# A change to a kernel

A Trainium2 kernel in raw Bass. Each change is traced through the code before it is run; then its result is given, and at the end why.

## The inputs

From the reference program:

~~~python
D_MODEL = 1024
BATCH = 1
SEQ = 512
DEPTH = 2
HEAD_DIM = 64
SB_HEADS = 8
SB_WIDTH = SB_HEADS * HEAD_DIM
SB_BLOCK = 128
LRU_WIDTH = 512
LRU_BLOCKS = 8
LRU_BLOCK_DIM = LRU_WIDTH // LRU_BLOCKS
LRU_C = 8.0
CONV_WIDTH = 4
AB_IN_WIDTH = 3 * SB_WIDTH + 2 * LRU_WIDTH
AB_MIX_WIDTH = SB_WIDTH + LRU_WIDTH
SWA_HEADS = 16
SWA_KV_HEADS = 4
SWA_GROUP = SWA_HEADS // SWA_KV_HEADS
SWA_WINDOW = 128
C_IN_WIDTH = (SWA_HEADS + 2 * SWA_KV_HEADS) * HEAD_DIM
C_MIX_WIDTH = SWA_HEADS * HEAD_DIM
ROPE_THETA = 10000.0
N_EXPERTS = 16
N_GROUPS = 4
GROUP_SIZE = N_EXPERTS // N_GROUPS
TOP_K = 2
D_FF = 512
PLE_DIM = 256
N_EVEN = (DEPTH + 1) // 2
N_ODD = DEPTH // 2
DEEPNORM_ALPHA = (2 * DEPTH) ** 0.25
DEEPNORM_BETA = (8 * DEPTH) ** -0.25
LN_EPS = 1e-5
kernel_name = "hybrid_sb_lru_swa_grouped_moe_deepnorm"
~~~

The reference program's inputs, by name, type and shape:

~~~text
x: float32 [1, 512, 1024]
p: float32 [2, 1, 512, 256]
positions: int32 [1, 512]
w_in_ab: float32 [1, 1024, 2560]
w_out_ab: float32 [1, 1024, 1024]
conv_w: float32 [1, 4, 512]
conv_b: float32 [1, 512]
lru_w_r: float32 [1, 8, 64, 64]
lru_b_r: float32 [1, 512]
lru_w_i: float32 [1, 8, 64, 64]
lru_b_i: float32 [1, 512]
lru_lambda: float32 [1, 512]
w_qkv_c: float32 [1, 1024, 1536]
w_out_c: float32 [1, 1024, 1024]
sinks_c: float32 [1, 16]
ln_mix_g: float32 [2, 1024]
ln_mix_b: float32 [2, 1024]
ln_ffn_g: float32 [2, 1024]
ln_ffn_b: float32 [2, 1024]
w_router: float32 [1024, 16]
b_router: float32 [16]
exp_w_gate: float32 [2, 16, 1024, 512]
exp_w_up: float32 [2, 16, 1024, 512]
exp_w_down: float32 [2, 16, 512, 1024]
ple_w_proj: float32 [2, 256, 1024]
ple_w_gate: float32 [2, 1024, 1024]
ple_b_gate: float32 [2, 1024]
~~~

## The kernel

This version passes the check below. Parts that the changes do not touch are left out, as marked.

~~~python
import concourse.bass as bass
from concourse import mybir
from contextlib import ExitStack
F32 = mybir.dt.float32
BF16 = mybir.dt.bfloat16
I32 = mybir.dt.int32
ALU = mybir.AluOpType
ACT = mybir.ActivationFunctionType
AX = mybir.AxisListType
P = 128
D = 1024
S = 512
DEPTH = 2
NT = S // P
# ... lines 15 to 22 left out
NE, NG, GS = 16, 4, 4
# ... lines 24 to 45 left out
def trunk(nc, x, p, positions, w_in_ab, w_out_ab, conv_w, conv_b, lru_w_r, lru_b_r, lru_w_i,
# ... lines 47 to 49 left out
    with ExitStack() as ctx:
        def sb(name, shape, dt=F32):
            return ctx.enter_context(nc.sbuf_tensor(name, shape, dt))
        def sem(name):
            return ctx.enter_context(nc.semaphore(name))
        ring = sb("ring", [P, SLOTS * SLOT_W])
        x_tok = sb("x_tok", [P, NT, D])
        xT = sb("xT", [P, DC, S])
        vec_mix = sb("vec_mix", [P, 2, D])
# ... lines 59 to 72 left out
        stri_bf = sb("stri_bf", [P, P], BF16)
        ones_bf = sb("ones_bf", [P, P], BF16)
# ... lines 75 to 79 left out
        mask_bf = sb("mask_bf", [P, NT, NE], BF16)
# ... lines 81 to 84 left out
        mv = sb("mv", [P, NT, 2])
        lnp = sb("lnp", [P, NT, 4])
        sm = sb("sm", [P, 4, 24])
        bank = [ctx.enter_context(nc.psum_tensor(f"bank{i}", [P, 512], F32)) for i in range(8)]
        x_dram = [nc.dram_tensor(f"x_rows{i}", [S, D], F32).ap() for i in range(DEPTH)]
# ... lines 90 to 121 left out
        vec_ffn = wk(0, 2048).rearrange("p (k n) -> p k n", k=2)
# ... lines 123 to 135 left out
        rsel = route[:, 0:64].rearrange("p (t e) -> p t e", t=NT)
# ... lines 137 to 151 left out
        s_dve = sem("dve_step")
# ... lines 153 to 158 left out
        s_conv = sem("conv_ready")
        gate_full = sem("lru_gates_summed")
        gate_out = sem("lru_gates_read")
        s_T = sem("lru_tanh_ready")
        s_u2 = sem("lru_u2_ready")
        s_sq = sem("lru_root_ready")
        s_lru = sem("lru_ready")
        z_full = sem("z_summed")
        z_out = sem("z_copied")
        s_neg = sem("neg_abs_ready")
        s_ln1p = sem("log1p_ready")
        s_sp = sem("softplus_ready")
        s_spm = sem("softplus_masked")
        c_full = sem("after_summed")
        s_arg = sem("arg_ready")
        s_w = sem("w_ready")
        s_wm = sem("w_masked")
        y_full = sem("y_summed")
        y_out = sem("y_copied")
        op_full = sem("out_proj_summed")
# ... lines 179 to 187 stand in the diff
        s_lg = sem("logits_shifted")
        s_ex = sem("router_exp_ready")
        s_mask = sem("mask_ready")
        rk_full = sem("ranks_summed")
        s_onehot = sem("onehot_ready")
        id_full = sem("table_summed")
        s_idx = sem("table_ready")
        s_most = sem("most_ready")
        xe_full = [sem(f"xe_gathered{i}") for i in range(2)]
        xa_full = sem("xe_low_transposed")
        xa_out = sem("xe_low_copied")
        xb_full = sem("xe_high_transposed")
        xb_out = sem("xe_high_copied")
        g_full = sem("gate_summed")
        u_full = sem("up_summed")
        s_th = sem("tanh_ready")
        s_hg = sem("silu_ready")
        s_h = sem("hidden_ready")
        ht_full = sem("hidden_transposed")
        ht_out = sem("hidden_copied")
# ... lines 208 to 258 left out
        def _(sp):
            for t in range(NT):
                sp.dma_start(x_tok[:, t, :], x[0, t * P:(t + 1) * P, :]).then_inc(s_x[t], 16)
# ... lines 262 to 336 left out
        def _(pe):
            mm, tr = nc.tensor.matmul, nc.tensor.transpose
# ... lines 339 to 349 left out
            def turn_x(t):
                for a in range(2):
                    turn4(lambda k: x_tok[:, t, 4 * a + k::DC])
# ... lines 353 to 363 left out
            for n in range(20):
                kind, j = n // 4, n % 4
# ... lines 366 to 368 left out
                else:
                    w = weights(L_IN + kind)
                o = bank[2 + n % 4]
                wait(pe, proj_out, n - 3)
                for c in range(DC):
                    if kind < 4:
                        last = mm(o[:, :], w[:, c, j * P:(j + 1) * P], xT[:, c, :], start=c == 0, stop=c == DC - 1)
                    else:
                        last = mm(o[:, :], xT[:, c, j * P:(j + 1) * P], w[:, c, :], start=c == 0, stop=c == DC - 1)
                last.then_inc(proj_full, 1)
                if 8 <= n < 8 + LC:
# ... lines 380 to 384 left out
                    for k in range(2):
                        wait(pe, gate_out, 2 * c - 1 + k)
                        mm(bank[6 + k][:, :], w_bd[:, k, c, :], xc[:, c, :], start=True, stop=True).then_inc(gate_full, 1)
            def z_scores(h):
                r, c = HD * (h % 2), h // 2
                wait(pe, z_out, h)
                for kt in (0, 1, 3, 2):
                    o = SEG[kt]
                    b, o = bank[2 + o // 512], o % 512
                    last = mm(b[:, o:o + S - kt * P], kT[r:r + HD, c, kt * P:(kt + 1) * P], qT[r:r + HD, c, kt * P:S],
                              start=True, stop=True)
                last.then_inc(z_full, 1)
            def after_sums(h):
# ... lines 398 to 400 left out
                for kt in (0, 1, 3, 2):
                    b, o = bank[5 + SEG[kt] // 512], SEG[kt] % 512
                    for k2 in range(kt, NT):
                        width = S - k2 * P
                        last = mm(b[:, o + (k2 - kt) * P:o + (k2 - kt) * P + width],
# ... lines 406 to 408 left out
            def weigh(h):
                pe.wait_ge(s_wm, h + 1)
                wait(pe, y_out, h - 1)
                for qt in range(NT):
                    for kt in range(qt + 1):
                        o = SEG[kt] + (qt - kt) * P
                        last = mm(bank[h % 2][:, qt * HD:(qt + 1) * HD], zb[h % 3][:, o:o + P],
# ... lines 416 to 429 left out
            def out_proj(i, t):
                for n in range(2):
                    K = 8 * i + 2 * t + n
                    w = weights(L_OUT[i] + n)
                    wait(pe, op_out, K - 3)
                    for c in range(DC):
                        src = gr[:, c - 4, :] if i == 0 and c >= 4 else xT[:, c, :]
                        last = mm(bank[2 + K % 4][:, :], src[:, t * P:(t + 1) * P], w[:, c, :], start=c == 0, stop=c == DC - 1)
                    last.then_inc(op_full, 1)
            def turn_normed(i, kind, t):
                pe.wait_ge(s_xln, 4 * (2 * i + kind) + t + 1)
                turn_x(t)
            def logits(i, t):
                for c in range(DC):
                    last = mm(bank[6][:, t * NE:(t + 1) * NE], xT[:, c, t * P:(t + 1) * P], w_rt[:, c, :],
# ... lines 445 to 448 left out
                for t in range(NT + 2):
                    if t < NT:
                        out_proj(i, t)
                    if t >= 2:
                        xT_ready()
                        logits(i, t - 2)
                    if 1 <= t <= NT:
                        turn_normed(i, 0, t - 1)
            def table_sums(done, ready, value):
                pe.wait_ge(ready, value)
                for e in range(NE):
                    for t in range(NT):
                        last = mm(bank[4][:, 2 * e:2 * e + 2], onehot[t][:, e, :], tok_id[:, t, :], start=t == 0, stop=t == NT - 1)
                last.then_inc(done, 1)
            def router(i):
                pe.wait_ge(s_p, 16 * (i + 1))
                for b in range(2):
                    turn4(lambda k: p_tok[:, 2 * b + k % 2, (k // 2) * P:(k // 2 + 1) * P])
                pe.wait_ge(s_mask, i + 1)
                pe.wait_ge(tr_out, n_tr[0])
                for t in range(NT):
                    for t2 in range(t + 1):
                        mm(bank[3][:, t * NE:(t + 1) * NE], (stri_bf if t2 == t else ones_bf)[:, :], mask_bf[:, t2, :],
                           start=t2 == 0, stop=t2 == t)
                for t in range(NT):
                    last = mm(bank[3][:, NT * NE:(NT + 1) * NE], ones_bf[:, :], mask_bf[:, t, :], start=t == 0, stop=t == NT - 1)
                last.then_inc(rk_full, 1)
                table_sums(id_full, s_onehot, i + 1)
            def experts(i):
                N0 = NE * i
                L = L_MOE[i]
                def turn_xe(half, par, E):
                    b = bank[1 - half]
                    for k in range(4):
                        last = tr(b[:, k * P:(k + 1) * P], xe[par][:, 4 * half + k::DC], ident[:, :])
                    last.then_inc((xa_full, xb_full)[half], 1)
                def gate_up(par, E, n, j):
                    pe.wait_ge(xa_out, E + 1)
                    pe.wait_ge(xb_out, E + 1)
                    wait(pe, s_h, E - 1)
                    for k in range(2):
                        w = weights(n + k, j)
                        for c in range(DC):
                            last = mm(bank[2 + 2 * par + k][:, :], xeT[par][:, c, :], w[:, c, :], start=c == 0, stop=c == DC - 1)
                        last.then_inc((g_full, u_full)[k], 1)
                def turn_hidden(par, E):
                    pe.wait_ge(s_h, E + 1)
                    for k in range(FC):
                        last = tr(bank[0][:, k * P:(k + 1) * P], hh[par][:, k::FC], ident[:, :])
                    last.then_inc(ht_full, 1)
                def down(par, E, n, j, half):
# ... lines 500 to 504 left out
                    for c in range(FC):
                        last = mm(bank[6 + half][:, :], hT[par][:, c * P:(c + 1) * P], w[:, c, half * 512:(half + 1) * 512],
# ... lines 507 to 537 left out
            def window(i, w):
# ... lines 539 to 541 left out
                with pe.Fori(0, NE) as e:
# ... lines 543 to 551 left out
                    for k in range(2):
                        for c in range(DC):
                            last = mm(bank[2 + k][:, :], xeT[0][:, c, :], slot(own + k)[:, c * 512:(c + 1) * 512], start=c == 0, stop=c == DC - 1)
# ... lines 555 to 560 left out
                    for k in range(2):
                        for c in range(FC):
                            last = mm(bank[6 + k][:, :], hT[0][:, c * P:(c + 1) * P], slot(own + 2)[:, c * D + k * 512:c * D + (k + 1) * 512],
# ... lines 564 to 566 left out
            def ple_and_turn(i):
                def gate(t, n):
                    K = 8 * i + 2 * t + n
                    w = weights(L_PLE[i] + n)
                    wait(pe, s_pg, K - 3)
                    for c in range(DC):
                        last = mm(bank[2 + K % 4][:, :], xT[:, c, t * P:(t + 1) * P], w[:, c, :], start=c == 0, stop=c == DC - 1)
                    weights(L_PLE[i] + 2)
                    w = slot(L_PLE[i] + 2)[:, 0:2048].rearrange("p (c n) -> p c n", c=2)
                    wait(pe, s_pp, K - 1)
                    for c in range(2):
                        last = mm(bank[6 + n][:, :], pT[:, c, t * P:(t + 1) * P], w[:, c, n * 512:(n + 1) * 512],
# ... lines 579 to 593 left out
            def qkv():
                xT_ready()
                for t in range(NT + 1):
                    if t < NT:
                        for n in range(3):
                            K = 3 * t + n
                            w = weights(L_QKV + n)
                            wait(pe, qkv_out, K - 5)
                            for c in range(DC):
                                last = mm(bank[2 + K % 6][:, :], xT[:, c, t * P:(t + 1) * P], w[:, c, :], start=c == 0, stop=c == DC - 1)
# ... lines 604 to 608 left out
            def scores(u):
# ... lines 610 to 612 left out
                for g in (0, 2, 1, 3):
# ... lines 614 to 616 left out
                    last = mm(o, qT1[r:r + HD, h // 2, b * P:(b + 1) * P], kT1[r:r + HD, kv, lo:(b + 1) * P], start=True, stop=True)
                last.then_inc(sc_full, 1)
            def swa():
# ... lines 620 to 629 left out
                def weigh_v(u):
# ... lines 631 to 636 left out
                    for g in range(GRP):
                        for j in js:
                            last = mm(bank[6 + u % 2][:, g * HD:(g + 1) * HD], pT1[u % 2][:, j, g * P:(g + 1) * P],
# ... lines 640 to 672 left out
        def _(act):
            A = nc.scalar.activation
            n_tr, n_seq = [0], [0]
            def link(inst):
                inst.then_inc(s_act, 1)
                n_seq[0] += 1
                act.wait_ge(s_act, n_seq[0])
            def copy_out(dst, view="p (c s) -> p c s", **kw):
                n = n_tr[0]
                act.wait_ge(tr_full, n + 1)
                A(dst, bank[n % 2][:, :].rearrange(view, **kw), ACT.Copy).then_inc(tr_out, 1)
                n_tr[0] += 1
            def copy_x(t):
                for a in range(2):
                    copy_out(xT[:, 4 * a:4 * a + 4, t * P:(t + 1) * P], c=4)
# ... lines 688 to 691 left out
            act.dma_start(vec_mix[:, 0, :], ln_mix_g[0].partition_broadcast(P)).then_inc(s_vmix, 16)
            act.dma_start(vec_mix[:, 1, :], ln_mix_b[0].partition_broadcast(P)).then_inc(s_vmix, 16)
# ... lines 694 to 702 left out
            A(lru_p[:, 0:4, :], bank[0][:, 0:16].rearrange("p (k c) -> p k c", k=4), ACT.Copy)
            A(conv_p[:, :, :], bank[0][:, 16:32].rearrange("p (w c) -> p w c", w=4), ACT.Copy)
            A(route[:, 0:4], bank[0][:, 32:36], ACT.Copy).then_inc(tr_out, 1)
            n_tr[0] += 1
            for t in range(NT):
                copy_x(t)
            act.wait_ge(s_lrup, 1)
            A(lru_p[:, 5, :], lru_p[:, 5, :], ACT.Exp).then_inc(s_lrup, 1)
            act.wait_ge(s_ang, 2)
            A(cos_t[:, :, :], cos_t[:, :, :], ACT.Sin).then_inc(s_rope, 1)
            A(sin_t[:, 1, :, :], sin_t[:, 1, :, :], ACT.Sin).then_inc(s_rope, 1)
            for n in range(20):
                kind, j = n // 4, n % 4
                act.wait_ge(proj_full, n + 1)
                dst = ((xr, gr, qT, kT, v0)[kind])[:, j, :]
                A(dst, bank[2 + n % 4][:, :], ACT.Gelu_apprx_tanh if kind == 1 else ACT.Copy).then_inc(proj_out, 1)
                if n == 15:
                    act.wait_ge(s_u2, LC)
                    A(gi[:, :, :], gi[:, :, :], ACT.Sqrt, scale=-1.0).then_inc(s_sq, 1)
                if 9 <= n < 9 + LC:
# ... lines 723 to 727 left out
                    A(r_t, bank[6][:, :], ACT.Tanh, scale=0.5, bias=lru_p[:, 1, c:c + 1]).then_inc(gate_out, 1)
                    act.wait_ge(gate_full, 2 * c + 2)
                    A(gi[:, c, :], bank[7][:, :], ACT.Tanh, scale=0.5, bias=lru_p[:, 2, c:c + 1]).then_inc(gate_out, 1)
                    act.wait_ge(gate_out, 2 * c + 1)
                    A(r_t, r_t, ACT.Tanh, scale=lru_p[:, 4, c:c + 1], bias=lru_p[:, 4, c:c + 1]).then_inc(s_T, 1)
            def z_copy(h):
                act.wait_ge(z_full, h + 1)
                wait(act, y_full, h - 2)
                for b, (o, n) in enumerate(((0, 512), (512, 512), (1024, 256))):
                    last = A(zb[h % 3][:, o:o + n], bank[2 + b][:, 0:n], ACT.Copy, scale=HD ** -0.5)
                last.then_inc(z_out, 1)
            def log1p_exp(h):
                act.wait_ge(s_neg, h + 1)
                link(A(tb[h % 2], tb[h % 2], ACT.Exp))
                A(tb[h % 2], tb[h % 2], ACT.Ln, bias=1.0).then_inc(s_ln1p, 1)
            act.wait_ge(s_lru, 1)
            z_copy(0)
            log1p_exp(0)
            for h in range(SBH):
                if h + 1 < SBH:
                    z_copy(h + 1)
                    log1p_exp(h + 1)
                act.wait_ge(s_arg, h + 1)
# ... lines 751 to 767 stand in the diff
                act.dma_start(vec_ffn[:, 0, :], ln_ffn_g[i].partition_broadcast(P)).then_inc(s_vffn, 16)
                act.dma_start(vec_ffn[:, 1, :], ln_ffn_b[i].partition_broadcast(P)).then_inc(s_vffn, 16)
                act.dma_start(b_ple, ple_b_gate[i].partition_broadcast(P)).then_inc(s_vffn, 16)
                if i + 1 < DEPTH:
                    act.wait_ge(s_xln, 8 * i + 4)
                    act.dma_start(vec_mix[:, 0, :], ln_mix_g[i + 1].partition_broadcast(P)).then_inc(s_vmix, 16)
                    act.dma_start(vec_mix[:, 1, :], ln_mix_b[i + 1].partition_broadcast(P)).then_inc(s_vmix, 16)
            def router(i):
                act.wait_ge(s_lg, i + 1)
                A(r_probs, r_probs, ACT.Exp).then_inc(s_ex, 1)
                for b in range(2):
                    copy_out(pT[:, :, b * 256:(b + 1) * 256], c=2)
            def experts(i):
                N0 = NE * i
                def tanh(par, E):
                    act.wait_ge(g_full, E + 1)
                    wait(act, s_h, E - 1)
                    A(th[par], bank[2 + 2 * par][:, :], ACT.Tanh, scale=0.5).then_inc(s_th, 1)
                def xe_copy(half, par, E):
                    act.wait_ge((xa_full, xb_full)[half], E + 1)
                    A(xeT[par][:, 4 * half:4 * half + 4, :], bank[1 - half][:, :].rearrange("p (c s) -> p c s", c=4), ACT.Copy)\
                        .then_inc((xa_out, xb_out)[half], 1)
                def y_copy(half, par, E, wr):
# ... lines 791 to 793 left out
                    A(yy[par][:, half * 512:(half + 1) * 512], bank[6 + half][:, :], ACT.Copy).then_inc(ye_out, 1)
# ... lines 795 to 822 left out
            def window(i, w):
                step, written = ov[i, w][2:4]
                def expert(e, peeled):
# ... lines 826 to 828 left out
                    for k in range(2):
                        last = A(xeT[0][:, 4 * k:4 * k + 4, :], bank[k][:, :].rearrange("p (c s) -> p c s", c=4), ACT.Copy)
                    last.then_inc(step, 1)
                    before("tanh")
                    A(th[0], bank[2][:, :], ACT.Tanh, scale=0.5).then_inc(step, 1)
                    before("y_out")
                    if not peeled:
                        act.wait_ge(written, e * 16)
                    for k in range(2):
                        last = A(yy[0][:, k * 512:(k + 1) * 512], bank[6 + k][:, :], ACT.Copy)
                    last.then_inc(step, 1)
                    act.wait_ge(step, e * OV + at["y_out"])
                    dst = y_dram[i][w][0:P, :] if peeled else y_dram[i][w][bass.ds(e * P, P), :]
                    act.dma_start(dst, yy[0]).then_inc(written, 16)
                expert(0, True)
                with act.Fori(1, NE) as e:
                    expert(e, False)
                act.wait_ge(written, 16 * NE)
            def ple(i):
                def tanh(k):
                    act.wait_ge(s_pg, 8 * i + k + 1)
                    A(gt[k % 2], gt[k % 2], ACT.Tanh, scale=0.5).then_inc(s_pt, 1)
                def after(t):
                    if i + 1 < DEPTH:
                        copy_x(t)
# ... lines 854 to 872 stand in the diff
                for t in range(NT + 1):
                    if t < NT:
                        wait(act, s_rot, t - 1)
                        for n in range(3):
                            K = 3 * t + n
                            act.wait_ge(qkv_full, K + 1)
                            b = bank[2 + K % 6]
                            if n < 2:
                                A(raw[t % 2][:, n * 512:(n + 1) * 512], b[:, :], ACT.Copy).then_inc(qkv_out, 1)
                            else:
                                A(raw[t % 2][:, 1024:1280], b[:, 0:256], ACT.Copy)
                                A(v1[:, t, :], b[:, 256:512], ACT.Copy).then_inc(qkv_out, 1)
                    if t >= 1:
                        ts = slice((t - 1) * P, t * P)
                        copy_out(qT1[:, 0:4, ts], c=4)
                        copy_out(qT1[:, 4:8, ts], c=4)
                        copy_out(kT1[:, :, ts], c=4)
            def swa():
                def probs(u):
# ... lines 892 to 895 left out
                    for g in range(GRP):
                        A(sc[u % 3][:, g, lo:], sc[u % 3][:, g, lo:], ACT.Exp, bias=m[:, 4 + g:5 + g], accum_out=m[:, 8 + g:9 + g])
                    A(m[:, 12:16], m[:, 12:16], ACT.Exp).then_inc(s_pr, 1)
                probs(0)
                probs(1)
                for u in range(UNITS + 2):
                    if u < UNITS:
                        act.wait_ge(pt_full, u + 1)
                        wait(act, pv_full, u - 1)
                        if u >= SWA_KV:
                            A(pT1[u % 2][:, 0, :], bank[0][:, :], ACT.Copy).then_inc(pt_prev, 1)
                        A(pT1[u % 2][:, 1, :], bank[1][:, :], ACT.Copy).then_inc(pt_cur, 1)
                    if u + 2 < UNITS:
                        probs(u + 2)
                    if u >= 2 and (u - 2) % SWA_KV == SWA_KV - 1:
                        b = (u - 2) // SWA_KV
                        for a in range(2):
                            copy_out(xT[:, 4 * a:4 * a + 4, b * P:(b + 1) * P], c=4)
            for i in range(DEPTH):
# ... lines 915 to 921 stand in the diff
                overflow(act, i, window, y_wr)
                ple(i)
            act.wait_ge(s_out, 16 * NT)
        @block.vector
        def _(dve):
            V = nc.vector
            n_seq = [0]
            def link(inst):
                inst.then_inc(s_dve, 1)
                n_seq[0] += 1
                dve.wait_ge(s_dve, n_seq[0])
            dve.wait_ge(s_posn, 16)
            V.tensor_copy(rows[32:36, :], pos_row).then_inc(s_posf, 1)
            dve.wait_ge(tr_out, 1)
            nl, e, s, q, acc = (lru_p[:, k, :] for k in (3, 5, 6, 7, 4))
            link(V.tensor_scalar(nl, nl, -1.0, None, ALU.mult))
            link(V.scalar_tensor_tensor(e, nl, -1.0, nl, ALU.mult, ALU.min))
            V.tensor_scalar(lru_p[:, 1:3, :], lru_p[:, 1:3, :], 0.5, None, ALU.mult).then_inc(s_lrup, 1)
            dve.wait_ge(s_const, 2)
# ... lines 941 to 974 left out
            def decay(c):
# ... lines 976 to 981 left out
                V.scalar_tensor_tensor(gi[:, c, :], r_t, 2.0, r_t, ALU.subtract, ALU.mult).then_inc(s_u2, 1)
# ... lines 983 to 1003 left out
                    last = V.tensor_tensor(zb[h % 3][:, o:o + n], bank[5 + b][:, 0:n], zb[h % 3][:, o:o + n], ALU.add)
                last.then_inc(s_arg, 1)
            def y_copy(h):
                dve.wait_ge(y_full, h + 1)
                if h == 0:
                    dve.wait_ge(s_lru, 1)
                V.tensor_copy(y_sb[:, :, h * HD:(h + 1) * HD], bank[h % 2][:, 0:NT * HD].rearrange("p (t d) -> p t d", t=NT))\
                 .then_inc(y_out, 1)
            softplus(0)
            for h in range(SBH + 1):
                if h + 1 < SBH:
                    softplus(h + 1)
                if h < SBH:
                    argument(h)
                if h >= 1:
                    y_copy(h - 1)
            def ln_stats(i, kind, t):
                for k in range(2):
                    last = V.bn_stats(st[:, t, k, :], x_tok[:, t, k * 512:(k + 1) * 512])
# ... lines 1023 to 1034 stand in the diff
                    for n in range(2):
                        K = 8 * i + 2 * t + n
                        dve.wait_ge(op_full, K + 1)
                        xs = x_tok[:, t, n * 512:(n + 1) * 512]
# ... lines 1039 to 1046 stand in the diff
                    last = V.tensor_tensor(onehot[t], rwin[:, t, :].unsqueeze(2).to_broadcast([P, NE, P]),
                                           slots_bf[:, :].unsqueeze(1).to_broadcast([P, NE, P]), ALU.is_equal)
                return last
            def table(link=link):
                sums = bank[4][:, 0:2 * NE].rearrange("p (e k) -> p e k", k=2)
                link(V.tensor_copy(route[:, 192:224], bank[4][:, 0:2 * NE]))
                two = route[:, 192:224].rearrange("p (e k) -> p e k", k=2)
                return V.tensor_tensor(idx_i[:, :], two[:, :, 0], two[:, :, 1], ALU.add)
            def router(i):
                off = [14336 + 64]
                def tmp(n):
                    off[0] += n
                    return work[:, off[0] - n:off[0]]
                pr = r_probs
                te = pr.rearrange("p (t e) -> p t e", t=NT)
                gx = pr.rearrange("p (g x) -> p g x", x=GS)
                t1, c1, oh1, oh2, pr2, rk = (tmp(64) for _ in range(6))
                v3 = lambda a: a.rearrange("p (g x) -> p g x", x=GS)
                t3 = lambda a: a.rearrange("p (t e) -> p t e", t=NT)
                g1, g2, mk, gsum, geq, ohg, m1, m2 = (tmp(16) for _ in range(8))
# ... lines 1067 to 1070 left out
                def first_max(src3, mx, oh3, t3_, c3, mk_, n, key_):
                    link(V.tensor_reduce(mx, src3, AX.X, ALU.max))
                    link(V.tensor_tensor(t3_, src3, over(mx, n), ALU.is_equal))
                    link(V.tensor_tensor(c3, t3_, key_, ALU.mult))
                    link(V.tensor_reduce(mk_, c3, AX.X, ALU.max))
                    link(V.tensor_tensor(oh3, c3, over(mk_, n), ALU.is_equal))
                dve.wait_ge(lg_full, i + 1)
                link(V.tensor_tensor(te, bank[6][:, 0:NT * NE].rearrange("p (t e) -> p t e", t=NT),
                                     b_rt[:, :].unsqueeze(1).to_broadcast([P, NT, NE]), ALU.add))
                link(V.tensor_reduce(gm, te, AX.X, ALU.max))
                V.tensor_tensor(te, te, over(gm, NE), ALU.subtract).then_inc(s_lg, 1)
                dve.wait_ge(s_ex, i + 1)
                link(V.tensor_reduce(den, te, AX.X, ALU.add))
                link(V.reciprocal(den, den))
                link(V.tensor_tensor(te, te, over(den, NE), ALU.mult))
                first_max(gx, g1, v3(oh1), v3(t1), v3(c1), mk, GS, key)
                link(V.scalar_tensor_tensor(pr2, oh1, -4.0, pr, ALU.mult, ALU.add))
                first_max(v3(pr2), g2, v3(oh2), v3(t1), v3(c1), mk, GS, key)
                link(V.tensor_tensor(gsum, g1, g2, ALU.add))
                first_max(v3(gsum), gm, v3(ohg), v3(geq), v3(m1), p1, NG, key_g)
                V.tensor_tensor(v3(oh1), v3(oh1), over(ohg, GS), ALU.mult)
                V.tensor_tensor(m1, g1, ohg, ALU.mult)
                link(V.tensor_tensor(v3(oh2), v3(oh2), over(ohg, GS), ALU.mult))
# ... lines 1094 to 1114 stand in the diff
                    link(V.tensor_tensor(t1, t1, pr2, ALU.add))
                for k, oh in enumerate((oh1, oh2)):
                    link(V.tensor_tensor(pr2, t1, oh, ALU.mult))
                    link(V.tensor_reduce(p1, t3(pr2), AX.X, ALU.add))
                    link(V.tensor_copy(pos_i[:, 0, k, :], p1))
                    for w in range(1, WINDOWS):
                        link(V.tensor_scalar(p1, p1, float(-NE * P), None, ALU.add))
                        link(V.tensor_scalar(p2, p1, 0.0, float(8 * NE * P), ALU.is_lt, ALU.mult))
                        link(V.tensor_tensor(pos_i[:, w, k, :], p1, p2, ALU.add))
            def experts(i):
                N0 = NE * i
                def hT_copy(par, E):
                    dve.wait_ge(ht_full, E + 1)
                    V.tensor_copy(hT[par], bank[0][:, :]).then_inc(ht_out, 1)
                def hidden(par, E):
                    dve.wait_ge(s_th, E + 1)
                    V.scalar_tensor_tensor(th[par], th[par], 1.0, bank[2 + 2 * par][:, :], ALU.add, ALU.mult).then_inc(s_hg, 1)
                    dve.wait_ge(s_hg, E + 1)
                    dve.wait_ge(u_full, E + 1)
                    V.scalar_tensor_tensor(hh[par], th[par], 0.5, bank[3 + 2 * par][:, :], ALU.mult, ALU.mult).then_inc(s_h, 1)
# ... lines 1135 to 1143 left out
            def window(i, w):
# ... lines 1145 to 1150 left out
                    dve.wait_ge(own, 2)
                one_hots(w, link_1).then_inc(step, 1)
                dve.wait_ge(step, 2)
                table(link_2).then_inc(step, 1)
                with dve.Fori(0, NE) as e:
                    def before(name):
                        dve.wait_ge(step, e * OV + (at[name] - 1))
                    before("silu")
                    V.scalar_tensor_tensor(th[0], th[0], 1.0, bank[2][:, :], ALU.add, ALU.mult).then_inc(step, 1)
                    before("h")
                    V.scalar_tensor_tensor(hh[0], th[0], 0.5, bank[3][:, :], ALU.mult, ALU.mult).then_inc(step, 1)
                    before("hT_out")
                    V.tensor_copy(hT[0], bank[0][:, :]).then_inc(step, 1)
                dve.wait_ge(step, OV * NE + OV_ROUTE)
            def combine_and_ple(i):
                dve.wait_ge(s_vffn, 48 * (i + 1))
                def combine(t):
                    y = yg[t % 2]
                    dve.wait_ge(s_y1, NT * i + t + 1)
                    link(V.scalar_tensor_tensor(y[:, 0, :], y[:, 1, :], wgt[:, 1, t:t + 1], y[:, 0, :], ALU.mult, ALU.add))
# ... lines 1171 to 1178 stand in the diff
                    wait(dve, s_px, K - 1)
                    V.tensor_tensor(gt[n], bank[2 + K % 4][:, :], b_ple[:, n * 512:(n + 1) * 512], ALU.add).then_inc(s_pg, 1)
                def gated(t, n):
                    K = 8 * i + 2 * t + n
                    dve.wait_ge(s_pt, K + 1)
                    V.scalar_tensor_tensor(gt[n], gt[n], 1.0, bank[6 + n][:, :], ALU.add, ALU.mult).then_inc(s_pp, 1)
                    dve.wait_ge(s_pp, K + 1)
                    xs = x_tok[:, t, n * 512:(n + 1) * 512]
                    return V.scalar_tensor_tensor(xs, gt[n], 0.5, xs, ALU.mult, ALU.add).then_inc(s_px, 1)
                combine(0)
                combine(1)
                for t in range(NT):
                    biased(t, 0)
                    biased(t, 1)
                    gated(t, 0)
                    gated(t, 1)
                    if t + 2 < NT:
                        combine(t + 2)
            def qkv():
                dve.wait_ge(s_rope, 3)
# ... lines 1199 to 1213 left out
            def swa():
                def softmax_in(u):
# ... lines 1216 to 1226 left out
                    link(V.tensor_reduce(m[:, 0:4], s_[:, :, lo:], AX.X, ALU.max))
                    link(V.tensor_tensor(m[:, 0:4], m[:, 0:4], sinks[:, GRP * kv:GRP * (kv + 1)], ALU.max))
                    V.tensor_scalar(m[:, 4:8], m[:, 0:4], -1.0, None, ALU.mult)
                    V.tensor_tensor(m[:, 12:16], sinks[:, GRP * kv:GRP * (kv + 1)], m[:, 0:4], ALU.subtract).then_inc(s_nm, 1)
# ... lines 1231 to 1259 left out
        def _(pool):
            G = nc.gpsimd
            n_seq = [0]
            def link(inst):
                inst.then_inc(s_pool, 1)
                n_seq[0] += 1
                pool.wait_ge(s_pool, n_seq[0])
            def select(ap, op, fill, base, pattern, mult):
                return G.affine_select(out=ap, in_=ap, pattern=pattern, compare_op=op, fill=fill, base=base, channel_multiplier=mult)
            link(G.memset(ident[:, :], 0.0))
            select(ident[:, :], ALU.not_equal, 1.0, 0, [[-1, P]], 1).then_inc(s_ident, 1)
            G.memset(w_bd[:, :, :, :], 0.0).then_inc(s_const, 1)
            for f in range(32):
                last = G.memset(band[:, f:f + 1], 10000.0 ** (-f / 32))
            last.then_inc(s_const, 1)
            G.memset(neg_tri[:, :], -1.0)
            G.memset(neg_ones[:, :], -1.0)
            G.memset(stri_bf[:, :], 1.0)
            G.memset(ones_bf[:, :], 1.0)
            G.memset(mhalf[:, :], -0.5)
            for k in range(4):
                G.memset(key4[:, k:k + 1], float(4 - k))
            link(G.iota(slot_i, pattern=[[1, P]], base=0, channel_multiplier=0))
            link(G.tensor_copy(slots_bf[:, :], slot_i))
            link(G.iota(slot_i[:, 0:NE], pattern=[[P, NE]], base=0, channel_multiplier=0))
            link(G.tensor_copy(e_base[:, :], slot_i[:, 0:NE]))
            link(G.iota(slot_i[:, 0:NT], pattern=[[0, NT]], base=0, channel_multiplier=1))
            link(G.tensor_copy(tok_id[:, :, 0], slot_i[:, 0:NT]))
            link(G.iota(slot_i[:, 0:NT], pattern=[[P, NT]], base=0, channel_multiplier=0))
            link(G.tensor_copy(tok_id[:, :, 1], slot_i[:, 0:NT]))
            select(neg_tri[:, :], ALU.is_ge, 0.0, 0, [[-1, P]], 1)
            select(stri_bf[:, :], ALU.is_gt, 0.0, 0, [[1, P]], -1).then_inc(s_const, 1)
            pool.wait_ge(s_rope, 2)
            link(G.memset(band[:, :], 0.0))
            link(select(band[:, :], ALU.is_ge, NEG, P, [[-1, 2 * P]], 1))
            link(select(band[:, :], ALU.is_gt, NEG, 0, [[1, 2 * P]], -1))
            G.tensor_scalar(sin_t[:, 0, :, :], sin_t[:, 1, :, :], -1.0, None, ALU.mult).then_inc(s_rope, 1)
            def mask(t, done):
                for kt in range(NT):
                    last = select(t[:, SEG[kt]:SEG[kt] + P], ALU.is_gt, 0.0, 0, [[1, P]], -1)
                last.then_inc(done, 1)
            def softplus_mask(h):
                pool.wait_ge(s_sp, h + 1)
                mask(tb[h % 2], s_spm)
            softplus_mask(0)
            for h in range(SBH):
                if h + 1 < SBH:
# ... lines 1307 to 1318 stand in the diff
                N0 = NE * i
                pool.wait_ge(s_idx, i + 1)
                pool.wait_ge(s_xd, 64 * (i + 1))
                for e in range(NE):
                    if e >= 2:
                        pool.wait_ge(xb_full, N0 + e - 1)
                    gather(xe[e % 2], x_dram[i], idx_i[:, e:e + 1], xe_full[e % 2])
            def window(i, w):
                _, loaded, step = ov[i, w][:3]
                for e in range(NE):
                    pool.wait_ge(step, OV * e + OV_ROUTE)
                    gather(xe[0], x_dram[i], idx_i[:, e:e + 1], ov[i, w][6])
                pool.wait_ge(step, OV * NE + OV_ROUTE)
                pool.wait_ge(ov[i, w][3], 16 * NE)
            def combine(i, most):
                for s in y_wr:
                    pool.wait_ge(s, 16 * (NE // 2) * (i + 1))
                def rows(t):
                    wait(pool, s_comb, NT * i + t - 1 if t >= 2 else 0)
                    for w in range(1, WINDOWS):
                        with pool.If(most > w * P):
                            for k in range(2):
                                gather(yg[t % 2][:, k, :], y_dram[i][w], pos_i[:, w, k, t:t + 1], ov[i, w][5],
                                       bounds_check=NE * P - 1, oob_is_err=False)
                            pool.wait_ge(ov[i, w][5], 32 * (t + 1))
                    for k in range(2):
                        gather(yg[t % 2][:, k, :], y_dram[i][0], pos_i[:, 0, k, t:t + 1], s_yg[t % 2],
                               bounds_check=NE * P - 1, oob_is_err=False)
# ... lines 1347 to 1353 stand in the diff
                for t in range(NT):
                    r = raw[t % 2].rearrange("p (h two f) -> p h two f", two=2, f=32)
                    o = rope_b.rearrange("p (h two f) -> p h two f", two=2, f=32)
                    pool.wait_ge(qkv_out, 3 * t + 3)
                    wait(pool, s_rot, t)
                    for k in range(2):
                        last = G.tensor_tensor(o[:, :, k, :], r[:, :, 1 - k, :],
                                               sin_t[:, k, t, :].unsqueeze(1).to_broadcast([P, 20, 32]), ALU.mult)
                    last.then_inc(s_ropeb, 1)
            for i in range(DEPTH):
# ... lines 1364 to 1370 stand in the diff
        "lru_b_i", "lru_lambda", "w_qkv_c", "w_out_c", "sinks_c", "ln_mix_g", "ln_mix_b", "ln_ffn_g",
        "ln_ffn_b", "w_router", "b_router", "exp_w_gate", "exp_w_up", "exp_w_down", "ple_w_proj",
        "ple_w_gate", "ple_b_gate"]
def kernel(**inputs):
    import numpy as _np
    import concourse.bacc as _bacc
    from concourse import mybir as _mybir
    from concourse.bass_utils import run_bass_kernel_spmd as _run
    nc = _bacc.Bacc("TRN2", target_bir_lowering=False, num_devices=1)
    arrays, args = {}, []
    for name in _INS:
        a = _np.ascontiguousarray(inputs[name])
        arrays[f"in_{name}_dram"] = a
        args.append(nc.dram_tensor(f"in_{name}_dram", a.shape, _mybir.dt.from_np(a.dtype), kind="ExternalInput").ap())
    args.append(nc.dram_tensor("out_0_dram", (1, S, D), _mybir.dt.float32, kind="ExternalOutput").ap())
    trunk(nc, *args)
    r = _run(nc, [arrays], core_ids=[0])
    return r.results[0]["out_0_dram"]
~~~

## The check

Each version is built for the chip and then run in the instruction-level simulator with its race detector on. The run must end, and the outputs must be finite and agree with the reference within bounds. A version can fail by a data race, a semaphore race, a deadlock, NaN or inf, wrong values, a read of memory that it has not written, or a refusal by the build. The simulator fills memory that was never written with NaN and refuses most reads of bytes that still belong to an earlier tile.

## Change 1, to the kernel above

~~~diff
--- before.py
+++ after.py
@@ -179,9 +179,7 @@
         op_out = sem("out_proj_added")
         s_ve = sem("ln_var_ready")
         s_rstd = sem("ln_rstd_ready")
-        s_nb = sem("ln_bias_ready")
-        s_xn = sem("ln_normed")
-        s_xg = sem("ln_scaled")
+        s_xc = sem("ln_centred")
         s_xln = sem("ln_ready")
         s_xd = sem("x_rows_written")
         lg_full = sem("logits_summed")
@@ -751,17 +749,11 @@
                 A(zb[h % 3], zb[h % 3], ACT.Exp).then_inc(s_w, 1)
             for t in range(NT):
                 copy_out(xT[:, 0:4, t * P:(t + 1) * P], c=4)
-            def normalize(i, kind, t):
-                act.wait_ge(s_nb, 4 * (2 * i + kind) + t + 1)
-                A(x_tok[:, t, :], x_tok[:, t, :], ACT.Identity, scale=lnp[:, t, 1:2], bias=lnp[:, t, 2:3]).then_inc(s_xn, 1)
-            def norm_and_copy(i):
-                for t in range(NT + 1):
-                    if t < NT:
-                        normalize(i, 0, t)
-                    if t >= 1:
-                        act.wait_ge(s_xln, 8 * i + t)
-                        act.dma_start(x_dram[i][(t - 1) * P:t * P, :], x_tok[:, t - 1, :]).then_inc(s_xd, 16)
-                        copy_x(t - 1)
+            def store_and_copy(i):
+                for t in range(NT):
+                    act.wait_ge(s_xln, 8 * i + t + 1)
+                    act.dma_start(x_dram[i][t * P:(t + 1) * P, :], x_tok[:, t, :]).then_inc(s_xd, 16)
+                    copy_x(t)
             def moe_loads(i):
                 act.wait_ge(op_full, 8 * (i + 1))
                 act.dma_start(p_tok, p[i, 0].rearrange("(t p) n -> p t n", p=P)).then_inc(s_p, 16)
@@ -854,19 +846,18 @@
                     else:
                         act.wait_ge(s_px, 8 * i + 2 * t + 2)
                         act.dma_start(out[0, t * P:(t + 1) * P, :], x_tok[:, t, :]).then_inc(s_out, 16)
-                def scale_and_norm(t):
+                def scale(t):
                     act.wait_ge(s_yg[t % 2], 32 * (2 * i + t // 2 + 1))
                     A(yg[t % 2][:, 0, :], yg[t % 2][:, 0, :], ACT.Copy, scale=wgt[:, 0, t:t + 1]).then_inc(s_y1, 1)
-                    normalize(i, 1, t)
-                scale_and_norm(0)
+                scale(0)
                 copy_x(0)
-                scale_and_norm(1)
+                scale(1)
                 copy_x(1)
                 for t in range(NT):
                     tanh(2 * t)
                     tanh(2 * t + 1)
                     if t + 2 < NT:
-                        scale_and_norm(t + 2)
+                        scale(t + 2)
                         copy_x(t + 2)
                     after(t)
             def qkv():
@@ -915,7 +906,7 @@
                 if i == 1:
                     qkv()
                     swa()
-                norm_and_copy(i)
+                store_and_copy(i)
                 moe_loads(i)
                 router(i)
                 experts(i)
@@ -1023,12 +1014,12 @@
                 link(last)
                 link(V.bn_aggr(mv[:, t, :], st[:, t, :, :]))
                 V.tensor_scalar(lnp[:, t, 0:1], mv[:, t, 1:2], EPS, None, ALU.add).then_inc(s_ve, 1)
-            def ln_bias(i, kind, t):
-                dve.wait_ge(s_rstd, 4 * (2 * i + kind) + t + 1)
-                V.scalar_tensor_tensor(lnp[:, t, 2:3], mv[:, t, 0:1], -1.0, lnp[:, t, 1:2], ALU.mult, ALU.mult).then_inc(s_nb, 1)
-            def ln_scale(i, kind, t, g):
-                dve.wait_ge(s_xn, 4 * (2 * i + kind) + t + 1)
-                V.tensor_tensor(x_tok[:, t, :], x_tok[:, t, :], g, ALU.mult).then_inc(s_xg, 1)
+            def ln_scale(i, kind, t, g, b):
+                K = 4 * (2 * i + kind) + t + 1
+                V.scalar_tensor_tensor(x_tok[:, t, :], x_tok[:, t, :], mv[:, t, 0:1], g, ALU.subtract, ALU.mult).then_inc(s_xc, 1)
+                dve.wait_ge(s_xc, K)
+                dve.wait_ge(s_rstd, K)
+                V.scalar_tensor_tensor(x_tok[:, t, :], x_tok[:, t, :], lnp[:, t, 1:2], b, ALU.mult, ALU.add).then_inc(s_xln, 1)
             def add_and_norm(i):
                 dve.wait_ge(s_vmix, 32 * (i + 1))
                 for t in range(NT):
@@ -1039,8 +1030,7 @@
                         last = V.scalar_tensor_tensor(xs, xs, ALPHA, bank[2 + K % 4][:, :], ALU.mult, ALU.add).then_inc(op_out, 1)
                     dve.wait_ge(op_out, 8 * i + 2 * t + 2)
                     ln_stats(i, 0, t)
-                    ln_bias(i, 0, t)
-                    ln_scale(i, 0, t, vec_mix[:, 0, :])
+                    ln_scale(i, 0, t, vec_mix[:, 0, :], vec_mix[:, 1, :])
             def one_hots(w, link=link):
                 link(V.tensor_scalar(rwin[:, :, :], rsel[:, :, :], float(-w * P), None, ALU.add))
                 for t in range(NT):
@@ -1094,21 +1084,21 @@
                 V.tensor_tensor(m2, g2, ohg, ALU.mult)
                 V.tensor_tensor(mask_bf[:, :, :], t3(oh1), t3(oh2), ALU.add).then_inc(s_mask, 1)
                 link(V.tensor_tensor(c1, oh1, oh2, ALU.add))
+                dve.wait_ge(rk_full, i + 1)
+                link(V.scalar_tensor_tensor(rsel, t3(bank[3][:, 0:64]), 1.0, t3(c1), ALU.add, ALU.mult))
+                link(V.tensor_scalar(rsel, rsel, 1.0, None, ALU.subtract))
+                one_hots(0).then_inc(s_onehot, 1)
+                dve.wait_ge(id_full, i + 1)
+                table().then_inc(s_idx, 1)
+                link(V.tensor_copy(rk, bank[3][:, 0:64]))
                 link(V.tensor_reduce(p1, v3(m1), AX.X, ALU.add))
                 link(V.tensor_reduce(p2, v3(m2), AX.X, ALU.add))
                 link(V.tensor_tensor(den, p1, p2, ALU.add))
                 link(V.reciprocal(den, den))
                 V.tensor_tensor(wgt[:, 0, :], p1, den, ALU.mult)
                 link(V.tensor_tensor(wgt[:, 1, :], p2, den, ALU.mult))
-                dve.wait_ge(rk_full, i + 1)
-                link(V.tensor_copy(rk, bank[3][:, 0:64]))
                 link(V.tensor_reduce(m1[:, 0:1], bank[3][:, 64:80], AX.X, ALU.max))
                 V.tensor_copy(most_i[:, :], m1[:, 0:1]).then_inc(s_most, 1)
-                link(V.scalar_tensor_tensor(rsel, t3(rk), 1.0, t3(c1), ALU.add, ALU.mult))
-                link(V.tensor_scalar(rsel, rsel, 1.0, None, ALU.subtract))
-                one_hots(0).then_inc(s_onehot, 1)
-                dve.wait_ge(id_full, i + 1)
-                table().then_inc(s_idx, 1)
                 link(V.tensor_tensor(t3(t1), t3(rk), e_base[:, :].unsqueeze(1).to_broadcast([P, NT, NE]), ALU.add))
                 for w in range(1, WINDOWS):
                     link(V.tensor_scalar(pr2, rk, float(w * P), float((NE - 1) * P), ALU.is_ge, ALU.mult))
@@ -1171,8 +1161,7 @@
                     V.scalar_tensor_tensor(x_tok[:, t, :], x_tok[:, t, :], ALPHA, y[:, 0, :], ALU.mult, ALU.add).then_inc(s_comb, 1)
                     dve.wait_ge(s_comb, NT * i + t + 1)
                     ln_stats(i, 1, t)
-                    ln_bias(i, 1, t)
-                    ln_scale(i, 1, t, vec_ffn[:, 0, :])
+                    ln_scale(i, 1, t, vec_ffn[:, 0, :], vec_ffn[:, 1, :])
                 def biased(t, n):
                     K = 8 * i + 2 * t + n
                     dve.wait_ge(pg_full, K + 1)
@@ -1307,12 +1296,10 @@
                     softplus_mask(h + 1)
                 pool.wait_ge(s_w, h + 1)
                 mask(zb[h % 3], s_wm)
-            def ln_parts(i, kind, t, b):
+            def inverse_root(i, kind, t):
                 K = 4 * (2 * i + kind) + t + 1
                 pool.wait_ge(s_ve, K)
                 G.tensor_tensor(lnp[:, t, 1:2], lnp[:, t, 0:1], mhalf[:, :], ALU.pow).then_inc(s_rstd, 1)
-                pool.wait_ge(s_xg, K)
-                G.tensor_tensor(x_tok[:, t, :], x_tok[:, t, :], b, ALU.add).then_inc(s_xln, 1)
             def gather(dst, rows, index, done, **bound):
                 G.indirect_dma_start(dst, None, rows, bass.IndirectOffsetOnAxis(ap=index, axis=0), **bound).then_inc(done, 16)
             def experts(i):
@@ -1347,7 +1334,7 @@
                 rows(0)
                 rows(1)
                 for t in range(NT):
-                    ln_parts(i, 1, t, vec_ffn[:, 1, :])
+                    inverse_root(i, 1, t)
                     if t + 2 < NT:
                         rows(t + 2)
             def rope():
@@ -1364,7 +1351,7 @@
                 if i == 1:
                     rope()
                 for t in range(NT):
-                    ln_parts(i, 0, t, vec_mix[:, 1, :])
+                    inverse_root(i, 0, t)
                 experts(i)
                 combine(i, overflow(pool, i, window))
 _INS = ["x", "p", "positions", "w_in_ab", "w_out_ab", "conv_w", "conv_b", "lru_w_r", "lru_b_r", "lru_w_i",
~~~

### Trace

1. The hunks in the diff's order.
- Semaphores: `s_nb`, `s_xn`, `s_xg` go; `s_xc` comes.
- ScalarE: `normalize` goes. `store_and_copy` waits `s_xln`, stores `x_tok` to `x_dram`, and fills `xT`.
- ScalarE ple: `scale` keeps only the `yg` scaling. The call site is renamed.
- VectorE: `ln_scale` becomes two in-place `scalar_tensor_tensor` on `x_tok`, using `mv`, `lnp[:, t, 1:2]`, g and b. `add_and_norm` calls it.
- VectorE router: `rsel`, `one_hots`, `table` and the `s_idx` increment move ahead of the weights, the `rk` copy and the `most` reduction. `rsel` reads `bank[3]` directly.
- VectorE combine: calls the new `ln_scale`.
- Pool: `ln_parts` shrinks to `inverse_root`, in three places.

2. Layer norm algebra. The first instruction gives (x - mean)·g and the second gives that ·rstd + b, which equals ((x - mean)·rstd)·g + b. The values agree. Each instruction has a [P,1] fp32 pointer scalar and two SBUF tensors spanning all partitions from 0, so the start quadrants match. Both are legal for VectorE.

3. Same-engine dependences. `mv` is written by `link(V.bn_aggr(...))`, which waits before the first new instruction. The second reads what the first wrote, and `dve.wait_ge(s_xc, K)` stands between them. The Trainium skill's VectorE page says the DRAIN does not make such a read safe, so that wait is needed. Counts: layer 0 kind 0 gives K = 1..4, kind 1 gives 5..8, layer 1 gives 9..16. `s_xc` receives one increment per call in that order, so each wait is met exactly.

4. `lnp[:, t, 1:2]`: Pool writes it after `s_ve` K and signals `s_rstd`; VectorE waits `s_rstd` K before reading. Could Pool overwrite it for kind 1 while kind 0 still reads? The kind 1 `s_ve` follows `combine(t)`, which waits `s_y1`. ScalarE reaches `scale` only after `act.wait_ge(s_xln, 8 * i + t + 1)` for every t. Closed.

5. Removed waits. ScalarE lost `s_nb` and the write of `x_tok`; its DMA reads `x_tok` after `s_xln`. Pool lost `s_xg` and the bias add; its gathers still wait `s_xd` at 64 and 128. The prefetch into `vec_mix` waits `s_xln` at 4 for i=0, which is the fourth second-instruction, and the g reads precede it through `s_xc`. Both vectors are covered on VectorE by `s_vmix` 32·(i+1) and `s_vffn` 48·(i+1).

6. Deadlock in combine? Pool runs `rows(0)`, `rows(1)`, `inverse_root(0)`, `rows(2)` (needs `s_comb` 1), `inverse_root(1)`, `rows(3)` (`s_comb` 2), `inverse_root(2)`, `inverse_root(3)`. VectorE in `combine(0)` posts `s_comb` and `s_ve` before needing `s_rstd`. `combine(2)` comes after `gated(0, 1)`; ScalarE does `scale(0)`, `copy_x(0)`, `scale(1)`, `copy_x(1)`, then `tanh(0)` and `tanh(1)`. No cycle shows in these lines; part of the PE ple loop is left out.

7. Mixing layer: PE does `out_proj(0)`, `out_proj(1)`, then turns tile 0, which needs `s_xln` 1. VectorE reaches it after `op_full` 2. ScalarE stores and copies tile 0. At the last tile, `s_xln` 4 is followed by the store of tile 3. This order runs through.

8. Router operands. `rsel` = (`bank[3]` + 1)·`c1`: `c1` is linked, `dve.wait_ge(rk_full, i + 1)` precedes, and there is one PSUM input. The value equals the old one from `rk`. `m1` and `m2` stay unread until after `one_hots`; their placement beside `onehot` depends partly on left-out lines. `p1` and `p2` are written and used after the table, which is consistent.

9. Who may reuse `bank[3]` once `s_idx` is signalled? The new order is `table().then_inc(s_idx, 1)`, then `V.tensor_copy(rk, bank[3][:, 0:64])`, two reduces, an add, a reciprocal, two products, then `V.tensor_reduce(m1[:, 0:1], bank[3][:, 64:80], ...)`. Formerly both bank reads preceded `s_onehot`, hence `table_sums`, `id_full` and `s_idx`.

10. Follow the other side for i=0, e=0. Pool waits `s_idx` 1 and `s_xd` 64, then gathers into `xe[0]` with `xe_full[0]`. PE transposes `xe[0]` into banks 1 and 0; ScalarE `xe_copy` raises `xa_out` and `xb_out` to 1. PE `gate_up(0, 0, ...)` waits `xa_out` 1, `xb_out` 1, and `wait(pe, s_h, E - 1)` with -1, which asks nothing. It writes `bank[2 + 2 * par + k]`: bank 2 for k=0 and bank 3 for k=1, full width 512.

11. Does anything in that chain carry the later VectorE reads? `s_idx` is posted by the table's add, before the `rk` copy. `s_xd`, `xe_full`, `xa_out` and `xb_out` come from DMAs and, after PE's transposes, from ScalarE, none waiting on a later VectorE step. `weights` waits on streamed weights; its body is left out. `s_most` is posted after the reads, but no printed PE line before `gate_up` waits on it. At i=1, E=16, `wait(pe, s_h, E - 1)` asks about the fifteenth or sixteenth `s_h`, all posted in layer 0, so it adds nothing.

12. So VectorE's reads of `bank[3]` columns 0:64 and 64:80 and PE's write of all 512 columns are unordered. The gather, transposes and copies probably take longer than the few short VectorE instructions, so values may survive, but that is timing and not order. The PSUM page asks for a semaphore guard per bank × quadrant, and says a TensorE write against a VectorE read there is a collision.

13. Par 1 uses banks 4 and 5. `bank[4]`'s table sums are read by the linked copy before `s_idx`, so that bank stays guarded. Bank 6 logits are read long before. The `pos_i` work reads only `rk`, `t1`, `oh1`, `oh2`. The fault is confined to `bank[3]`.

14. Weighing: the layer norm rewrite holds, with counts, operands and reuse closed. The router move drops the only visible order between the rank bank's readers and expert 0's up projection. With happens-before checking this is expected on every schedule, while wrong values would need an unlikely delay. A left-out PE wait in the expert schedule could rescue it. The forecast is a data race on `bank[3]`.

Verdict before the run: it fails with a data race (chance of passing: 12 in 100).

### Result

The version failed with a data race.

~~~text
PsumBankConflict: PSUM bank conflict (core 0): PE WRITE(bank3) and the earlier DVE READ(bank3) both use PSUM bank 3, partitions 0-31, and nothing orders them: the earlier instruction is DVE instruction #215 and engine PE is only synchronized with DVE instructions through #207.
Prior Instruction I-5510 : DVE TensorReduce wait:S[dve_step]>=110 out=[dt.float32@work_set+14880:[[15360, 128], [1, 1]]] in=[dt.float32@bank3_set+64:[[512, 128], [1, 16]]] op=AluOpType.max axis=AxisListType.X  update:S[dve_step]++1
Current Instruction I-1191 :  PE Matmult wait:S[ring_full2]>=32 out=[dt.float32@bank3_set:[[512, 128], [1, 512]]] in=[dt.float32@ring_set+8192:[[24576, 128], [1, 512]], dt.float32@work_set+7168:[[15360, 128], [1, 128]]] start_tensor_calc=True stop_tensor_calc=False tile_size=(128, 128) tile_position=(0, 0) 
~~~

## Trying a fix

Steps 9 to 12 found this. PE I-1191 writes all 512 columns of bank 3; VectorE I-5510, instruction #215, reads columns 64:80, while PE knows VectorE only through #207. `gate_up` needs `s_most`, posted after both linked reads; moving the reduction earlier would overwrite live `m1`.

~~~diff
--- before.py
+++ after.py
@@ -484,4 +484,5 @@
                     pe.wait_ge(xa_out, E + 1)
                     pe.wait_ge(xb_out, E + 1)
+                    pe.wait_ge(s_most, i + 1)
                     wait(pe, s_h, E - 1)
                     for k in range(2):
~~~

Each layer posts `s_most` once, after the linked `rk` copy and the linked reduction, so waiting for `i + 1` orders both reads before the up projection. VectorE reaches that post needing only `rk_full` and `id_full`, which PE signals before the experts, so no cycle arises. Later experts find the count already met. The remaining risk is a second fault in the moved router lines or the layer norm, whose scratch layout is partly left out. Chance of passing: 90 in 100.

The patched version passed the check.

The run confirms that waiting for `s_most` orders both reads before expert 0's write of bank 3, and that no second fault shows; the patched version was not run on a chip. It cures the fault and keeps the early table. It gives up overlap: the `bank[2]` matmuls wait too, though the wait is needed only before `k == 1`. The forecast's "needing only `rk_full` and `id_full`" is false: VectorE also waits `lg_full` and `s_ex` earlier in `router`.

## Why change 1 failed

The PSUM page of the Trainium skill decides it: accesses by two engines to one bank and quadrant need an order between them. In the kernel before the change, both reads stood before `s_onehot` and `s_idx`, so the chain to expert 0 carried them.

On a chip, an overlap would raise `PSUM_COLLISION` and spoil the read, and an earlier matmul would replace the counts. Whether the gather's delay always hides this was not run.

The trace in hindsight. Steps 9 to 11 decided it, and they hold. One detail is false: step 13 says that the `pos_i` work reads only `rk`, `t1`, `oh1` and `oh2`, but the printed lines also read `e_base`, `pr2`, `p1` and `p2`. None of these is `bank[3]`, so its conclusion stands. Recounts agree: eight VectorE instructions follow the table's add up to and including the max, `s_xc` runs 1 to 16, and bank 3 is k=1 at par 0. Step 11's "fifteenth or sixteenth" is exactly 15, and layer 0 posts 16.

Step 6 left part of the PE ple loop unseen, step 8 the placement beside `onehot`, and step 11 the body of `weights`. The message settles the last: no hidden PE wait orders the read. The patched version keeps the layer norm rewrite and the early table, so the doubts of steps 6 and 8 raise nothing in the simulator. Step 12's guess that values may survive was not run.

To carry over. When a semaphore increment is moved earlier on an engine, list the PSUM reads and writes that now follow it, and trace the chain it releases to the next access by another engine to the same bank and quadrant. Test first-trip waits with real values, since one like `E - 1` at E=0 holds nothing.
